# A change to a kernel

A Trainium2 kernel in raw Bass. Each change is traced through the code before it is run; then its result is given, and at the end why.

## The inputs

From the reference program:

~~~python
D_MODEL = 1024
BATCH = 1
SEQ = 1024
DEPTH = 2
DEC_BATCH = 1
DEC_SEQ = 512
PAST_LEN = 128
GRID_W = 64
NA_HEADS = 8
NA_HEAD_DIM = 64
NA_WIN_ROWS = 8
NA_WIN_COLS = 16
NA_W = NA_HEADS * NA_HEAD_DIM
CONV_CH = 512
CONV_WIDTH = 31
MLA_HEADS = 8
MLA_NOPE = 64
MLA_ROPE = 32
MLA_V = 64
Q_LORA = 256
KV_LORA = 128
ROPE_THETA = 10000.0
ATTN_BLOCK = 128
MLA_W = MLA_HEADS * MLA_V
FNET_GROUPS = 4
FNET_GROUP_DIM = 128
FNET_W = FNET_GROUPS * FNET_GROUP_DIM
PLE_DIM = 256
EPS = 1e-6
N_EVEN = (DEPTH + 1) // 2
N_ODD = DEPTH // 2
EVEN_SPLITS = (NA_W, NA_W, NA_W, NA_W, CONV_CH, CONV_CH, CONV_CH)
ODD_SPLITS = (Q_LORA, KV_LORA, MLA_ROPE, MLA_W, FNET_W, FNET_W)
EVEN_IN = sum(EVEN_SPLITS)
ODD_IN = sum(ODD_SPLITS)
kernel_name = "hybrid_natten_conformer_mla_fnet_encoder"
_drawn_inputs = setup_inputs
def setup_inputs(seed: int = 0) -> dict:
    key = jax.random.key(seed)
    ks = jax.random.split(key, 24)
    f32 = jnp.float32
    def nrm(k, shape, fan_in):
        return jax.random.normal(k, shape, f32) * (fan_in ** -0.5)
    def gain(k, shape):
        return 1.0 + 0.02 * jax.random.normal(k, shape, f32)
    return {
        "x_prompt": jax.random.normal(ks[0], (BATCH, SEQ, D_MODEL), f32),
        "x_sample": jax.random.normal(ks[1], (DEC_BATCH, DEC_SEQ, D_MODEL), f32),
        "p_prompt": jax.random.normal(ks[2], (DEPTH, BATCH, SEQ, PLE_DIM), f32),
        "p_sample": jax.random.normal(ks[3], (DEPTH, DEC_BATCH, DEC_SEQ, PLE_DIM), f32),
        "g_pre": gain(ks[4], (DEPTH, D_MODEL)),
        "g_post": gain(ks[5], (DEPTH, D_MODEL)),
        "w_ple": nrm(ks[6], (DEPTH, PLE_DIM, D_MODEL), PLE_DIM),
        "w_ple_gate": nrm(ks[7], (DEPTH, D_MODEL, D_MODEL), D_MODEL),
        "w_in_e": nrm(ks[8], (N_EVEN, D_MODEL, EVEN_IN), D_MODEL),
        "rpb": 0.1 * jax.random.normal(ks[9], (N_EVEN, NA_HEADS, 2 * NA_WIN_ROWS - 1, 2 * NA_WIN_COLS - 1), f32),
        "dw_w": nrm(ks[10], (N_EVEN, CONV_WIDTH, CONV_CH), CONV_WIDTH),
        "dw_b": 0.02 * jax.random.normal(ks[11], (N_EVEN, CONV_CH), f32),
        "cln_g": gain(ks[12], (N_EVEN, CONV_CH)),
        "cln_b": 0.02 * jax.random.normal(ks[13], (N_EVEN, CONV_CH), f32),
        "w_out_e": nrm(ks[14], (N_EVEN, NA_W + CONV_CH, D_MODEL), NA_W + CONV_CH),
        "w_in_o": nrm(ks[15], (N_ODD, D_MODEL, ODD_IN), D_MODEL),
        "q_norm_g": gain(ks[16], (N_ODD, Q_LORA)),
        "kv_norm_g": gain(ks[17], (N_ODD, KV_LORA)),
        "w_uq": nrm(ks[18], (N_ODD, Q_LORA, MLA_HEADS * (MLA_NOPE + MLA_ROPE)), Q_LORA),
        "w_ukv": nrm(ks[19], (N_ODD, KV_LORA, MLA_HEADS * (MLA_NOPE + MLA_V)), KV_LORA),
        "w_out_o": nrm(ks[20], (N_ODD, MLA_W + FNET_W, D_MODEL), MLA_W + FNET_W),
    }
def setup_inputs(seed=0):
    import zlib
    import numpy as np
    out = dict(_drawn_inputs(seed))
    spreads = {}
    factors = {'g_post': 2.951,
     'rpb': 3.265,
     'cln_g': 3.467,
     'cln_b': 3.714,
     'q_norm_g': 8.0,
     'kv_norm_g': 8.0}
    for name, (base, spread) in spreads.items():
        noise = np.random.default_rng([zlib.crc32(name.encode()), seed]).standard_normal(out[name].shape)
        drawn = base * np.exp(spread * noise) if base else spread * noise
        out[name] = __import__('jax').numpy.asarray(drawn.astype(out[name].dtype))
    for name, factor in factors.items():
        out[name] = (out[name] * factor).astype(out[name].dtype)
    return out
~~~

## The kernel

This version passes the check below. Parts that the changes do not touch are left out, as marked.

~~~python
import math
from contextlib import ExitStack
import concourse.bass as bass
from concourse import mybir
import numpy as np
F32 = mybir.dt.float32
F32R = mybir.dt.float32r
ALU = mybir.AluOpType
ACT = mybir.ActivationFunctionType
AX = mybir.AxisListType
P = 128
D = 1024
SEQS = (1024, 512)
TOK = sum(SEQS)
# ... lines 15 to 19 left out
DH = 64
ROPE = 32
# ... lines 22 to 38 left out
class Ctx:
# ... lines 40 to 54 left out
    def sem(self, name):
        s = self.nc.alloc_semaphore(name=name)
        self.sems.append(s)
        return s
# ... lines 59 to 83 left out
    def sb(self, name, shape, dt=F32):
        return self.stack.enter_context(self.nc.sbuf_tensor(name, shape, dt))
# ... lines 86 to 93 left out
    def sb(self, name, shape, dt=F32):
        off = -(-self.at // 32) * 32
        self.at = off + 4 * math.prod(shape[1:])
        return self.nc.alloc_sbuf_tensor_at(name, list(shape), dt, offset=off)
# ... lines 98 to 109 left out
    hi = g.W[0][:, pair % 2, off:off + QCOLS]
    lo = g.W[1][:, pair % 2, off:off + QCOLS]
# ... lines 112 to 167 left out
def in_even(g, na, os):
    nc = g.nc
    names = ["u0", "u1", "q", "v", "k", "ga", "gb"]
    sb = g.region(g.after_rows).sb
# ... lines 172 to 198 left out
    ps = st.enter_context(nc.psum_tensor("ie_ps", [P, 6, HALF], F32))
    ps_n = st.enter_context(nc.psum_tensor("ie_ps_n", [P, 2, HALF], F32))
# ... lines 201 to 275 left out
    def _(sp):
# ... lines 277 to 287 left out
        for t in range(4):
            load_x(t)
            if t == 1:
                sp.dma_start(g.ident[:], g.c_ident).then_inc(ident_in, 16)
# ... lines 292 to 378 left out
    def _(act):
# ... lines 380 to 402 left out
        for u, kd in enumerate(kinds):
# ... lines 404 to 427 left out
            else:
# ... lines 429 to 431 left out
                dst = stage_hi[:, s % 4].bitcast(F32) if kd == "v" else stage_hi[:, s % 4]
                act.activation(by_tile(n, dst), from_rows(n, ps[:, u % 6]), ACT.Copy, scale=SCALE[n]).then_inc(ev_act, 1)
    @g.cur.vector
    def _(dve):
# ... lines 436 to 486 left out
        def low_unit(u):
# ... lines 488 to 491 left out
            dst, src = by_tile(n, stage[:, sl]), from_rows(n, ps[:, u % 6])
# ... lines 493 to 534 left out
    def _(pe):
        def conv_rows(t):
# ... lines 537 to 539 left out
            for c in range(4):
                tr = pe.transpose(ps_n[:, t % 2, c * P:(c + 1) * P], cin[:, t % 2, c * P:(c + 1) * P], g.ident[:])
            tr.then_inc(conv_t, 1)
        def turn_group(v):
# ... lines 544 to 547 left out
            for j in range(4):
                tr = pe.transpose(turned_at(v)[:, j * P:(j + 1) * P], x_at(4 * b + j)[:, k * P:(k + 1) * P], g.ident[:])
            tr.then_inc(htr, 1)
# ... lines 551 to 562 left out
        for i, n in enumerate(names):
            project(g, pe, n, n[0] in "uqk", U_FIRST if i == 0 else U_ORDER if i == 1 else FM_ORDER, ps, 12 * i, before, mm_done, 6,
                    step=step if i == 0 else None)
    st.close()
# ... lines 567 to 573 stand in the diff
    def __getitem__(self, name):
        return self.sems[name]
    def give(self, eng, *names):
        for n in names:
            if self.CREDIT[n]:
                eng.sem_inc(self[n], self.CREDIT[n])
    def wait(self, eng, name, count):
        eng.wait_ge(self[name], count + self.CREDIT[name])
J = 2 * NT
DRAIN = 10
def pair_loop(eng, body, drain=None):
    body(0, range(J), lambda i: 0 <= i < J)
    with eng.Fori(1, HEADS // 2) as pair:
        body(pair * 2, range(J), lambda i: True)
    for step in range(J, J + DRAIN):
# ... lines 589 to 612 stand in the diff
W0 = (0, 8, 24, 32)
COLTYPE = (0, 1, 1, 2)
NA_T = 12
NA_U = 6
# ... lines 617 to 620 left out
class EvenHeads:
    def __init__(self, g):
# ... lines 623 to 625 left out
        self.T = e[:, 1536:3840].rearrange("p (b a k) -> p b a k", b=2, a=3)
        self.v_raw = e[:, 3840:5376].rearrange("p (w d) -> p w d", d=DH)
        self.rowm = e[:, 5376:6144].rearrange("p (b k) -> p b k", b=2)
        self.K = g.W[0][:, 1, 0:TOK]
# ... lines 630 to 638 stand in the diff
    def load_first_rows(self, sp):
        self.load_rows(sp, 0)
        sp.dma_start(self.rowm.rearrange("p b k -> p (b k)"), self.g.c_rowm).then_inc(self.rowm_in, 16)
# ... lines 642 to 648 stand in the diff
        load_head(self.g, sp, 0, self.K, self.Q1, self.Q2, self.qk_in)
    def clear_first(self, dve, mm_done, used):
        dve.wait_ge(mm_done, used)
        for q in (self.Q2, self.odd_Q2):
            dve.memset(q.bitcast(F32), 0.0).then_inc(self.zeroed, 1)
    def first_table(self, pool):
        pool.wait_ge(self.xt_in, 16)
        pool.wait_ge(self.rowm_in, 16)
        for b in range(2):
            row_masked(pool, self.T[:, b], self.xt, self.rowm, b).then_inc(self.tabled, 1)
# ... lines 659 to 663 left out
def row_masked(pool, dst, xt, rowm, b):
    return pool.tensor_tensor(dst, xt[:, :, P * (1 - b):P * (4 - b)],
                              rowm[:, b].rearrange("p (a k) -> p a k", a=1).broadcast_to([P, 3, 384]), ALU.add)
def natten(g, even, rows, os):
    nc = g.nc
    with ExitStack() as st:
        region = g.region(g.base)
        sb = lambda name, shape, dt=F32: region.sb("na_" + name, shape, dt)
# ... lines 672 to 678 stand in the diff
        vraw = sb("v_raw", [P, 24, P])
        V = sb("v", [P, 2, 24, P], F32R)
        S = sb("s", [P, 3, 384])
        mins, tick = sb("min", [P, 3]), sb("tick", [P, 3])
        sums, rinv = sb("sums", [P, NA_U, 2]), sb("rinv", [P, 2, 2])
        PT = [sb("pt_hi", [P, 2, 6, P], F32R), sb("pt_lo", [P, 2, 6, P], F32R)]
        pv_sb = sb("pv", [P, 2, 256])
        out = sb("out", [P, 2, NT, P])
        ps_s = st.enter_context(nc.psum_tensor("na_ps_s", [P, 2, HALF], F32))
        ps_t = st.enter_context(nc.psum_tensor("na_ps_t", [P, 2, 2, HALF], F32))
        ps_pv = st.enter_context(nc.psum_tensor("na_ps_pv", [P, HALF], F32))
        ps_back = st.enter_context(nc.psum_tensor("na_ps_back", [P, HALF], F32))
# ... lines 691 to 702 stand in the diff
        def chunks(u):
            return 3 if prompt(u) else 2
        @g.block("natten").sync
        def _(sp):
            def load_qk(h):
                if h >= 2:
                    sp.wait_ge(scored, NA_T * (h - 1))
                load_head(g, sp, h, K[h % 2], Q1[h % 2], Q2[h % 2], qk_in[h % 2])
            def load_xt(h):
# ... lines 712 to 714 left out
                sp.dma_start(xt[h % 2].rearrange("p a k -> p (a k)"), g.xt3[h]).then_inc(xt_in[h % 2], 16)
            def load_v(hp):
# ... lines 717 to 719 left out
                for w in range(4):
                    sp.dma_start(vraw[:, 6 * w:6 * w + 6, cols],
                                 g.v.rearrange("c r b d -> (c r) b d")[4 * W0[w]:4 * W0[w] + P, :, hp * P:(hp + 1) * P][:, :, cols]).then_inc(v_in, 16)
            def store(hp):
                sp.wait_ge(normed, 2 * NA_U * (hp + 1))
                for b in range(NB):
                    sp.dma_start(g.attn[0].rearrange("(b r m c) d -> b c r m d", b=NB, r=8, m=4)[b, :, :, :, hp * P:(hp + 1) * P],
                                 out[:, hp % 2, 4 * b:4 * b + 4]).then_inc(attn_out[hp % 2], 16)
# ... lines 728 to 754 left out
            for i in range(2):
                sp.wait_ge(attn_out[i], 16 * NB * HEADS // 4)
        @g.cur.gpsimd
        def _(pool):
            def table(h):
                s = h % 2
                pool.wait_ge(xt_in[s], 16 * (h // 2 + 1))
                if h >= 2:
                    pool.wait_ge(minned, NA_T * (h - 1))
                for b in range(2):
                    row_masked(pool, T[s][:, b], xt[s], rowm, b).then_inc(tabled, 1)
            def split_v(h):
                s = h % 2
                raw = vraw[:, :, s * DH:s * DH + DH] if h else even.v_raw
                if h == 0:
                    pool.wait_ge(even.v_in, 64)
                    pool.wait_ge(*projected)
                else:
                    pool.wait_ge(v_in, 64 * (h // 2 + 1))
                if h >= 2:
                    pool.wait_ge(weighed, NA_U * (h - 1))
# ... lines 776 to 794 left out
        def _(pe):
            def scores(j):
                h, i = j // NA_T, j % NA_T
                s, (b, cb), n = h % 2, NA_TILE[i], NA_KEYS[i]
                if i == 0:
                    pe.wait_ge(qk_in[s], QK_IN * (h // 2 + 1))
# ... lines 801 to 806 left out
                dst = ps_s[:, j % 2, 0:P * n].rearrange("p (r k) -> p r k", k=P)
                pe.matmul(dst, Q1[s][:, q:q + P], keys, start=True, stop=False)
                pe.matmul(dst, Q2[s][:, q:q + P], keys, start=False, stop=True).then_inc(scored, 1)
            def turn(j):
# ... lines 811 to 816 left out
                for c in range(chunks(u)):
                    tr = pe.transpose(ps_t[:, u % 2, a, c * P:(c + 1) * P], S[:, j % 3, c * P:(c + 1) * P], g.ident[:])
                tr.then_inc(turned, 1)
            def weigh(u):
# ... lines 821 to 826 left out
                if u >= 1:
                    pe.wait_ge(copied, u)
                else:
                    pe.wait_ge(*g.in_even_normed)
                if prompt(u):
                    both = ps_pv[:, 0:256].rearrange("p (a q) -> p a q", a=2)
# ... lines 833 to 835 left out
                    for part in range(2):
                        pe.matmul(ps_pv[:, 0:P], v(cw, 0), PT[part][:, u % 2, 0], start=False, stop=False, skip_group_check=True)
                        mm = pe.matmul(ps_pv[:, P:2 * P], v(cw, 3), PT[part][:, u % 2, 5], start=False, stop=part == 1, skip_group_check=True)
                else:
                    for a in range(2):
                        for part in range(2):
                            for c in range(2):
                                mm = pe.matmul(ps_pv[:, a * P:(a + 1) * P], v(2 * i + a, 4 + c), PT[part][:, u % 2, 2 * a + c],
                                               start=a + part + c == 0, stop=part + c == 2, skip_group_check=True)
# ... lines 845 to 857 stand in the diff
                        scores(2 * u + a)
                    if 0 <= u - 1 < NPAIRS:
                        turn(2 * (u - 1) + a)
                if 0 <= u - 3 < NPAIRS:
# ... lines 862 to 865 left out
        def _(act):
            def exp(j):
                act.wait_ge(minned, j + 1)
                n = P * NA_KEYS[j % NA_T]
                act.activation(S[:, j % 3, 0:n], S[:, j % 3, 0:n], ACT.Exp, bias=mins[:, j % 3:j % 3 + 1], scale=-1.0,
                               accum_out=sums[:, j // 2 % NA_U, j % 2:j % 2 + 1]).then_inc(exped, 1)
            def high(u):
                act.wait_ge(turned, 2 * u + 2)
                if u >= 2:
                    act.wait_ge(weighed, u - 1)
                n = chunks(u) * P
                act.copy(PT[0][:, u % 2, 0:2 * chunks(u)].rearrange("p (a c) k -> p a (c k)", a=2), ps_t[:, u % 2, :, 0:n]).then_inc(hi, 1)
            def copy(u):
                act.wait_ge(weighed, u + 1)
                if u >= 2:
                    act.wait_ge(back, u - 1)
                act.copy(pv_sb[:, u % 2], ps_pv[:, 0:256]).then_inc(copied, 1)
# ... lines 883 to 891 left out
        def _(dve):
            def minimum(j):
                h, i = j // NA_T, j % NA_T
                s, (b, cb), n = h % 2, NA_TILE[i], NA_KEYS[i]
                if i == 0:
                    dve.wait_ge(xt_in[s], 16 * (h // 2 + 1))
# ... lines 898 to 907 left out
                at = lambda part: PT[part][:, u % 2, 0:2 * chunks(u)].rearrange("p (a c) k -> p a (c k)", a=2)
                dve.tensor_tensor(at(1), ps_t[:, u % 2, :, 0:n], at(0).bitcast(F32), ALU.subtract).then_inc(lo, 1)
            def norm(u):
                h, i = u // NA_U, u % NA_U
# ... lines 912 to 918 stand in the diff
                    for done in g.in_even_stored:
# ... lines 920 to 926 stand in the diff
                for a in range(2):
                    if u < NPAIRS:
                        minimum(2 * u + a)
                if 0 <= u - 2 < NPAIRS:
# ... lines 931 to 934 left out
def rows_turned(pe, src, dst, ident, n):
    for k in range(n):
        tr = pe.transpose(dst[:, k * P:(k + 1) * P], src[:, k * P:(k + 1) * P], ident)
    return tr
class OutRows:
# ... lines 940 to 944 left out
        before = len(g.sems)
        sem = lambda n: g.sem(f"op{l}_{n}")
        self.rows_in = [sem("rows_in0"), sem("rows_in1")]
        self.side_in = [sem(f"side_in{i}") for i in range(4)]
        self.hi, self.lo = sem("hi"), sem("lo")
# ... lines 950 to 955 left out
    def load_side(self, sp, t):
        if self.l:
            dst, src = self.side(t).rearrange("p (c t) -> p c t", c=4), self.g.dmix[:, :, t * P:(t + 1) * P].rearrange("c p t -> p c t")
        else:
            dst, src = self.side(t), tiles_of(self.g.gate_b, t)
        sp.dma_start(dst, src).then_inc(self.side_in[t % 4], 16)
# ... lines 962 to 996 left out
        sem = lambda n: g.sem(pre + n)
        self.w_in, self.w_split = sem("pw_in"), sem("pw_split")
        self.p_in, self.p_split, self.mm = [sem("pp_in0"), sem("pp_in1")], sem("pp_split"), sem("ple_mm")
# ... lines 1000 to 1008 left out
        hi, lo = self.w[c]
# ... lines 1010 to 1014 left out
        hi, lo = [x[:, u % 2] for x in self.p]
# ... lines 1016 to 1024 left out
def out_proj(g, l, rows, ple):
# ... lines 1026 to 1028 left out
    with ExitStack() as st:
        inb, rows_in, side_in, hi, lo = rows.inb, rows.rows_in, rows.side_in, rows.hi, rows.lo
        mix = g.region(rows.end).sb(pre + "mix", [P, 2, HALF])
        region = g.region(rows.end + 8 * D)
        sb = lambda name, shape, dt=F32: region.sb(pre + name, shape, dt)
# ... lines 1034 to 1037 left out
        ps = st.enter_context(nc.psum_tensor(pre + "ps", [P, 8, HALF], F32))
        sem = lambda n: g.sem(pre + n)
# ... lines 1040 to 1213 left out
        def _(pe):
# ... lines 1215 to 1224 left out
            def turn_side(t):
# ... lines 1226 to 1230 left out
                rows_turned(pe, rows.side(t), half_at("side", t), g.ident[:], 4).then_inc(turned, 1)
# ... lines 1232 to 1236 left out
            def turn_main(t):
# ... lines 1238 to 1240 left out
                rows_turned(pe, mix[:, t % 2], half_at("main", t), g.ident[:], 4).then_inc(turned, 1)
# ... lines 1242 to 1255 left out
            for step in range(NT + 2):
# ... lines 1257 to 1262 left out
                if step >= 2:
# ... lines 1264 to 1269 left out
                    rows_turned(pe, inb[:, t % 2, 2:4].rearrange("p a c -> p (a c)"), full_at(t), g.ident[:], 8).then_inc(turned, 1)
        g.end()
def gate(g, l, ple, od, spent):
    nc = g.nc
    pre = f"gt{l}_"
    dst = g.x2 if l == 0 else g.y
    with ExitStack() as st:
        region = g.region(OP_ROWS)
        sb = lambda name, shape, dt=F32: region.sb(pre + name, shape, dt)
# ... lines 1279 to 1286 left out
        ps = st.enter_context(nc.psum_tensor(pre + "ps", [P, 2, HALF], F32))
        ps_t = st.enter_context(nc.psum_tensor(pre + "ps_t", [P, 2, D], F32))
        sem = lambda n: g.sem(pre + n)
        rows_in, gpre_in, x2a_in = [sem(f"rows_in{i}") for i in range(3)], sem("gpre_in"), [sem("x2a_in0"), sem("x2a_in1")]
        mm_done, tanhed, x2_rows, squared, pooled = sem("mm"), sem("tanhed"), sem("x2_rows"), sem("squared"), sem("pooled")
        stored = [sem(f"stored{i}") for i in range(3)]
        h_rows, turned, copied = sem("h_rows"), sem("turned"), sem("copied")
# ... lines 1294 to 1475 left out
        self.L = [g.region(g.base + 30720 * i).sb(f"la_{n}_part", [P, 3, TOK], F32R) for i, n in enumerate(("hi", "lo"))]
# ... lines 1477 to 1485 left out
        self.S = {"S2": at(73728, "s2", 4, HTOK), "S4": at(86016, "s4", 4, HTOK), "S3": at(98304, "s3", 4, HTOK)}
# ... lines 1487 to 1492 left out
        sem = lambda n: g.nc.alloc_semaphore(name="io_" + n)
        self.hi, self.lo, self.mm = sem("hi"), sem("lo"), sem("mm")
# ... lines 1495 to 1527 left out
class OddSums:
# ... lines 1529 to 1552 left out
    def store(self, sp, s):
        group, k = divmod(s, 4)
        sp.wait_ge(self.summed, 4 * (s + 1))
        dst = self.g.odd_sums[group, :, :, k * HALF:(k + 1) * HALF].rearrange("t p c -> p t c")
# ... lines 1557 to 1560 left out
def in_odd(g, od):
# ... lines 1562 to 1567 left out
    ps = st.enter_context(nc.psum_tensor("io_ps", [P, 6, HALF], F32))
    ps_t = st.enter_context(nc.psum_tensor("io_ps_t", [P, 2, HALF], F32))
    junk = ps_t[:, 0]
    sem = lambda n: g.sem("io_" + n)
    copied, taken, tanhed, gated, squared, pooled, latent_ops = (
        sem("copied"), sem("taken"), sem("tanhed"), sem("gated"), sem("squared"), sem("pooled"), sem("latent_ops"))
    consts_in, turned, hi, kr_copied = sem("consts_in"), sem("turned"), sem("lat_hi"), sem("kr_copied")
    sums = {n: sem("sum_" + n) for n in ("S1", "S2", "S3", "S4")}
    kr_stored, lat_in, stored = [sem(f"kr_stored{i}") for i in range(3)], [sem(f"lat_in{i}") for i in range(4)], [sem(f"stored{i}") for i in range(4)]
    lo, mm_done = la.done, od.mm
# ... lines 1578 to 1881 left out
    def _(pe):
        def turn(t):
# ... lines 1884 to 1889 left out
            for k in range(4):
                n = min(P, LATS - k * P)
                tr = pe.transpose(ps_t[0:n, t % 2, k * P:(k + 1) * P], od.lat[:, t % 4, k * P:k * P + n], g.ident[:])
# ... lines 1893 to 1929 left out
class Operands:
# ... lines 1931 to 1933 left out
        sb = lambda name, shape, dt=F32: region.sb("ml_" + name, shape, dt)
# ... lines 1935 to 1940 left out
        self.prepped = g.sem("ml_prepped")
# ... lines 1942 to 1949 left out
    def prep(self, g, pool, h, s):
# ... lines 1951 to 1958 left out
        pool.tensor_tensor(self.V[:, s, :, DH:P], self.xv[:], self.V[:, s, :, 0:DH].bitcast(F32), ALU.subtract).then_inc(self.prepped, 1)
def latent_fnet(g, la, ml):
# ... lines 1961 to 1965 left out
    qscale = g.region(g.base + 52224).sb("la_qscale", [P, TOK])
# ... lines 1967 to 1970 left out
    dft_ch = g.region(end + 1536).sb("fn_dft_ch", [P, 2 * P])
# ... lines 1972 to 1975 left out
    alt = g.region(g.base + 114048).sb("fn_alt", [1, HALF])
    halves = lambda ap: ap.rearrange("p (r e k) -> p r e k", e=2, k=P)
    Y = [[halves(ml.Q[i][:, 1]) for i in range(2)], [halves(ml.K[1 - i][:, 1]) for i in range(2)]]
    S = g.region(ml.end - 4 * TOK).sb("fn_s", [P, TOK])
# ... lines 1980 to 1982 left out
    ps = st.enter_context(nc.psum_tensor("la_ps", [P, 4, HALF], F32))
    ps_a, ps_b = ps[:, 0:2], ps[:, 2:4]
    L = la.L
    sem = lambda n: g.sem("la_" + n)
    scale_in, mm_done, by_act, by_dve, stored = sem("scale_in"), sem("mm"), sem("by_act"), sem("by_dve"), [sem(f"stored{i}") for i in range(NS)]
    sem = lambda n: g.sem("fn_" + n)
# ... lines 1989 to 2011 left out
    def _(sp):
# ... lines 2013 to 2022 left out
        sp.dma_start(qscale[:], g.c_qscale).then_inc(scale_in, 16)
        load(0)
        sp.dma_start(dft_ch[:], g.c_dft_ch).then_inc(consts_in, 16)
# ... lines 2026 to 2028 left out
        for i, (kind, n) in enumerate(groups):
            evacuated(sp, 3 * i + 2)
            src = stage[i % NS][:]
            if kind == "v":
                dst = g.vv[3 * n * P:(3 * n + 3) * P, :].rearrange("(t p) c -> p t c", p=P)
                src = src.rearrange("p (t c) -> p t c", c=HALF)
            elif kind == "k":
                dst = g.kn[2 * n:2 * n + 2].rearrange("h d t -> (h d) t")
            else:
                dst = g.qs[n]
            sp.dma_start(dst, src).then_inc(stored[i % NS], 16)
# ... lines 2040 to 2043 left out
            if i == 12:
                sp.wait_ge(folded, 3 * FOLDS)
                sp.dma_start(alt[:], g.c_alt).then_inc(alt_in, 16)
# ... lines 2047 to 2069 left out
    def _(dve):
        def fold(c):
# ... lines 2072 to 2081 left out
            for i, (t0, n) in enumerate(SEQ):
                dve.tensor_reduce(fsum[:, c, i], x[:, t0:t0 + n].rearrange("p (s two) -> p two s", two=2), AX.X, ALU.add).then_inc(folded, 1)
# ... lines 2084 to 2109 left out
        for i, (kind, n) in enumerate(groups):
# ... lines 2111 to 2115 left out
            if kind == "q":
                if i >= NS:
                    dve.wait_ge(stored[i % NS], 16 * (i // NS))
                for j in range(3):
# ... lines 2120 to 2122 left out
                    dve.tensor_tensor(stage[i % NS][:, cols], ps[:, u % 4], qscale[:, cols], ALU.mult).then_inc(by_dve, 1)
# ... lines 2124 to 2194 left out
    def _(pe):
# ... lines 2196 to 2213 left out
        def tokens(c, i, e):
# ... lines 2215 to 2222 left out
            dst, done = ((ps_a, a_mm), (ps_b, b_mm))[e]
# ... lines 2224 to 2273 left out
        for c in range(NGR):
# ... lines 2275 to 2282 left out
            pe.matmul(ps_half[:, 0:2], dft_ch[:, 0:P], falt[:, c], start=True, stop=True).then_inc(half_mm, 1)
# ... lines 2284 to 2294 left out
def mla(g, ml, bl, wb):
    nc = g.nc
    with ExitStack() as st:
        region = g.region(ml.end)
        sb = lambda name, shape, dt=F32: region.sb("mla_" + name, shape, dt)
        S = sb("s", [P, 2, 2 * HALF])
        mins = sb("min", [P, 3])
        sums, rinv = sb("sums", [P, NG, 2]), sb("rinv", [P, 2, 2])
        PT = [sb("pt_hi", [P, 2, 8, 256], F32R), sb("pt_lo", [P, 2, 8, 256], F32R)]
        pv_sb = sb("pv", [P, 2, 256])
        out = sb("out", [P, NT, HALF])
        ps_s = st.enter_context(nc.psum_tensor("mla_ps_s", [P, 2, 2 * HALF], F32))
# ... lines 2307 to 2313 stand in the diff
        LAST_STEPS = (-3, -2, -1, 0, 1, 2, 3)
# ... lines 2315 to 2327 stand in the diff
            wb.load_raw(sp, 0)
            for h in range(2, HEADS):
                sp.wait_ge(ml.prepped, h * ml.PREPS)
                ml.load(g, sp, h, slice(h * DH, (h + 1) * DH))
# ... lines 2332 to 2338 left out
            for w in range(4):
                if w == 1:
                    pl.wait(sp, "weighed", (HEADS - 1) * NG)
# ... lines 2342 to 2348 left out
        def _(pool):
            for h in range(1, HEADS):
                pl.wait(pool, "weighed", (h - 1) * NG)
# ... lines 2352 to 2357 left out
        def _(pe):
            pl.give(pe, "turned", "weighed", "back")
            pe.wait_ge(*g.fnet_half)
            def scores(h, j):
                t, s = j % NT, j // NT
                if t == 0:
                    pe.wait_ge(ml.prepped, h * ml.PREPS + (s + 1) * ml.PREPS)
                pl.wait(pe, "exped", h * NT + (j - 1))
# ... lines 2366 to 2370 left out
                mm.then_inc(pl["scored"], 1)
            def turn(h, j, b):
                if b == 0:
                    pl.wait(pe, "exped", h * NT + (j + 1))
                q = bat(j) + b
                pl.wait(pe, "lo", h * nb + (q - 1))
                for i in range(4):
                    tr = pe.transpose(ps_t[:, q % 2, i * P:(i + 1) * P], S[:, j % 2, (4 * b + i) * P:(4 * b + i + 1) * P], g.ident[:])
                tr.then_inc(pl["turned"], 1)
            def weigh(h, q, half):
                if half == 0:
                    pl.wait(pe, "lo", h * nb + bat(2 * q + 2))
                    pl.wait(pe, "copied", h * NG + q)
                k0, n = KEYS[2 * q % NT]
                for c in range(half * n // 2, (half + 1) * n // 2):
                    for part in range(2):
                        mm = pe.matmul(ps_pv[:, 0:256], ml.V[:, q // NG % 2, k0 + c], PT[part][:, q % 2, c],
                                       start=c + part == 0, stop=c + part == n)
                if half:
                    mm.then_inc(pl["weighed"], 1)
            def body(h, steps, live):
                for step in steps:
# ... lines 2393 to 2400 left out
                    if step % 2 and live(step - 7):
                        pe_back(pe, h * NG, (step - 7) // 2)
            pair_loop(pe, body)
        @g.cur.scalar
        def _(act):
            pl.give(act, "copied", "exped")
            def exp(h, j):
                pl.wait(act, "minned", h * NT + (j + 1))
                w = KEYS[j % NT][1] * P
                act.activation(S[:, j % 2, 0:w], ps_s[:, j % 2, 0:w], ACT.Exp, bias=mins[:, j % 3:j % 3 + 1], scale=-1.0,
                               accum_out=sums[:, j % NT // 2, j % 2:j % 2 + 1]).then_inc(pl["exped"], 1)
            def hi(h, j):
                if j % 2 == 0:
                    pl.wait(act, "weighed", h * NG + (j // 2 - 1))
# ... lines 2415 to 2417 left out
                for b in range(ML_BATCHES[j % NT]):
                    q = bat(j) + b
                    pl.wait(act, "turned", h * nb + (q + 1))
                    act.copy(PT[0][:, j // 2 % 2, 4 * b:4 * b + 4, j % 2 * P:(j % 2 + 1) * P],
                             ps_t[:, q % 2].rearrange("p (c k) -> p c k", k=P)).then_inc(pl["hi"], 1)
            LAST = HEADS * NT
            for step in range(LAST + DRAIN):
                if 0 <= step - 2 < LAST:
                    hi(0, step - 2)
                if step % 2 and 0 <= step - 5 < LAST:
                    act_copy(act, 0, (step - 5) // 2)
# ... lines 2429 to 2431 left out
                    wb.high(act, W_HIGH[step])
                if step == LAST + 4:
                    act.wait_ge(ml.prepped, HEADS * ml.PREPS)
                    for N in range(AHEAD):
                        bl.high(act, N)
        @g.cur.vector
        def _(dve):
            pl.give(dve, "lo", "normed")
            def minimum(h, j):
                pl.wait(dve, "scored", h * NT + (j + 1))
                dve.tensor_reduce(mins[:, j % 3:j % 3 + 1], ps_s[:, j % 2, 0:KEYS[j % NT][1] * P], AX.X, ALU.min).then_inc(pl["minned"], 1)
            def lo(h, j):
                for b in range(ML_BATCHES[j % NT]):
                    q = bat(j) + b
                    pl.wait(dve, "hi", h * nb + (q + 1))
                    at = lambda part: PT[part][:, j // 2 % 2, 4 * b:4 * b + 4, j % 2 * P:(j % 2 + 1) * P]
                    dve.tensor_tensor(at(1), ps_t[:, q % 2].rearrange("p (c k) -> p c k", k=P), at(0).bitcast(F32),
                                      ALU.subtract).then_inc(pl["lo"], 1)
            def body(h, steps, live):
                for step in steps:
                    if live(step):
                        minimum(h, step)
                    if step % 2 == 0 and live(step - 8):
                        q = (step - 8) // 2
                        dst = out[:, 2 * (q % NG):2 * (q % NG) + 2, bass.ds(h * DH + q // NG * DH, DH)]
                        dve_invert(dve, h * NG, q)
                        dve_norm(dve, h * NG, q, dst)
# ... lines 2459 to 2470 left out
NU = 7 * HT
RING, AHEAD = 6, 5
X1_STEP = [32, 33, 34, 36, 37, 38, 42, 43, 44, 46, 47, 48]
class Blocks:
    def __init__(self, g):
# ... lines 2476 to 2489 left out
        sem = lambda n: g.sem("bl_" + n)
        self.side_in, self.main_copied, self.copied = [sem("side_in0"), sem("side_in1")], sem("main_copied"), sem("copied")
        self.hi, self.lo, self.mm = sem("hi"), sem("lo"), sem("mm")
        self.sums = {n: sem("sum_" + n) for n in ("S1", "S2", "S3", "S4")}
# ... lines 2494 to 2509 left out
    def wait_rows(self, eng, m, half, k, j):
        if m:
            eng.wait_ge(self.copied, half * HT + j + 1)
# ... lines 2513 to 2516 left out
    def wait_source(self, eng, N):
        m, j, name = self.name(N)
        if name in self.sums:
            eng.wait_ge(self.sums[name], HT * m + j + 1)
# ... lines 2521 to 2534 left out
    def sum_s3(self, eng, m, j):
        eng.wait_ge(self.lo, self.entry(m, "A11", j) + 1)
        self.wait_rows(eng, m, 1, 0, j)
        eng.tensor_tensor(self.row(0, 0, j), self.row(0, 0, j), self.row(1, 0, j), ALU.subtract).then_inc(self.sums["S3"], 1)
    def sum_s2(self, eng, m, j):
        eng.wait_ge(self.sums["S3"], HT * m + j + 1)
# ... lines 2541 to 2543 left out
        eng.tensor_tensor(self.s2(m, j), self.row(1, 1, j), self.row(0, 0, j), ALU.subtract).then_inc(self.sums["S2"], 1)
    def sum_s1(self, eng, m, j):
        eng.wait_ge(self.sums["S3"], HT * m + j + 1)
        self.wait_rows(eng, m, 1, 1, j)
        eng.tensor_tensor(self.row(1, 0, j), self.row(1, 0, j), self.row(1, 1, j), ALU.add).then_inc(self.sums["S1"], 1)
    def sum_s4(self, eng, m, j):
        eng.wait_ge(self.lo, self.entry(m, "A12", j) + 1)
        eng.wait_ge(self.sums["S2"], HT * m + j + 1)
        eng.tensor_tensor(self.row(0, 1, j), self.row(0, 1, j), self.s2(m, j), ALU.subtract).then_inc(self.sums["S4"], 1)
# ... lines 2553 to 2557 left out
        sem = lambda n: g.sem("wb_" + n)
        self.raw_in, self.summed, self.hi, self.lo = sem("raw_in"), sem("summed"), sem("hi"), sem("lo")
# ... lines 2560 to 2620 left out
def out_and_gate(g, bl, wb):
# ... lines 2622 to 2624 left out
    with ExitStack() as st:
        ps_e = st.enter_context(nc.psum_tensor("og_ps_e", [P, 2, HALF], F32))
        ps = st.enter_context(nc.psum_tensor("og_ps", [P, 4, HALF], F32))
        ps_t = st.enter_context(nc.psum_tensor("og_ps_t", [P, 2, HALF], F32))
        turned_at = lambda t: (ps_t if t >= HT or t % 2 else ps_e)[:].rearrange("p a c -> p (a c)")
        sem = lambda n: g.sem("og_" + n)
# ... lines 2631 to 2763 left out
        def _(act):
# ... lines 2765 to 2767 left out
            def copy_rows(t):
                act.wait_ge(turned, t + 1)
                act.copy(bl.raw[:, :, :, t * P:(t + 1) * P].rearrange("p k e c -> p e k c"),
                         turned_at(t).rearrange("p (e k c) -> p e k c", e=2, c=P)).then_inc(bl.copied, 1)
# ... lines 2772 to 2787 left out
            for N in range(N_ALL + 1):
# ... lines 2789 to 2797 left out
                if N < HT or NU <= N < NU + HT or NU + 2 * HT <= N < NU + 3 * HT:
# ... lines 2799 to 2801 left out
                    dst = bl.u[:, N] if N < HT else bl.o11[:, N - NU] if N < NU + HT else saved(N - NU - 2 * HT)
                    act.copy(dst, ps[:, N % 4]).then_inc(u_copied, 1)
# ... lines 2804 to 2810 left out
        def _(dve):
# ... lines 2812 to 2854 left out
            def consume_gate(n):
# ... lines 2856 to 2863 left out
                elif i == 4:
                    dve.wait_ge(gate_taken, gate_count(3, j))
                    dve.wait_ge(bl.lo, bl.entry(1, "S2", j) + 1)
                    dve.wait_ge(bl.sums["S4"], HT + j + 1)
# ... lines 2868 to 2915 left out
        def _(pe):
# ... lines 2917 to 2941 left out
            def turn_main(t):
# ... lines 2943 to 2945 left out
                rows_turned(pe, bl.mix[:, t % 2], ps_t[:, t % 2], g.ident[:], 4).then_inc(main_turned, 1)
            def turn_x1(t):
                pe.wait_ge(x1_rows, 4 * (t + 1))
                if t >= HT:
                    pe.wait_ge(bl.copied, t)
                elif t >= 2:
                    pe.wait_ge(bl.copied, t - 1)
                else:
                    pe.wait_ge(bl.main_copied, NT)
                rows_turned(pe, bl.x[:, t % 3], turned_at(t), g.ident[:], 8).then_inc(turned, 1)
            def embedding(e):
                c = UNITS[e][1]
                if e < 2:
                    pe.wait_ge(bl.copied, HT - 1)
# ... lines 2960 to 2976 left out
        g.end()
def build(nc, io, phases=99):
    with ExitStack() as stack:
        g = Ctx(nc, stack)
# ... lines 2981 to 2988 stand in the diff
        g.raw_rounded = g.region(raw_at).sb("w_raw_rounded", [P, 2, QCOLS], F32R)
        g.raw_tiles = g.region(raw_at).sb("w_raw_tiles", [P, 4, HALF])
        g.ident = g.sb("ident", [P, P])
        g.zero = g.sb("zero", [P, 1])
# ... lines 2993 to 3008 left out
        def even_layer():
            even, os = EvenHeads(g), OddSums(g)
            in_even(g, even, os)
            rows = OutRows(g, 0)
            natten(g, even, rows, os)
# ... lines 3014 to 3028 left out
def lay_out(inputs):
    f = {k: np.ascontiguousarray(np.asarray(v)) for k, v in inputs.items()}
    chunks = lambda w: w.reshape(-1, P, w.shape[-1]).transpose(1, 0, 2).reshape(P, -1)
    def pair(*parts):
        a = np.concatenate([chunks(x) for x in parts], axis=1)
        return np.concatenate([a, np.zeros((P, PAIRCOLS - a.shape[1]), np.float32)], axis=1)
    p_fm = np.concatenate([f["p_prompt"][:, 0], f["p_sample"][:, 0]], 1).reshape(2, NT, P, PLE // P, P).transpose(0, 1, 4, 3, 2)
# ... lines 3036 to 3039 left out
    swap = lambda w: np.concatenate([w[..., ROPE // 2:], w[..., :ROPE // 2]], -1)
    uq = f["w_uq"][0].reshape(256, HEADS, DH + ROPE)
    uq = np.concatenate([uq, swap(uq[..., DH:])], -1).reshape(256, HEADS * P)
# ... lines 3043 to 3045 left out
    by = {
        "u0": pair(np.concatenate(ublk(0) + ublk(1), 1)), "u1": pair(np.concatenate(ublk(2) + ublk(3), 1)),
        "q": pair(q), "v": pair(v), "k": pair(k), "ga": pair(ga), "gb": pair(gb),
        "lat": pair(np.concatenate([cq, ckv, kr, swap(kr), np.zeros((D, 64), np.float32)], 1)),
# ... lines 3050 to 3056 left out
    def dft(n, fn):
        a = np.arange(n // 2)
        return (fn(2 * np.pi * (np.outer(a, a) % n) / n) * 0.5 / np.sqrt(n * P)).astype(np.float32)
# ... lines 3060 to 3062 left out
    dft_ch = np.concatenate([np.cos(a), -np.sin(a)], 1).astype(np.float32)
    alt = (1.0 - 2.0 * (np.arange(HALF) % 2))[None]
    pos = np.concatenate([np.arange(s, dtype=np.float32) for s in SEQS])
    inv = (np.float32(10000.0) ** (-np.arange(0, ROPE, 2, dtype=np.float32) / np.float32(ROPE))).astype(np.float32)
    ang = pos[:, None] * inv[None, :]
    cos, sin = np.cos(ang).astype(np.float32), np.sin(ang).astype(np.float32)
    rope_k = np.concatenate([cos, cos, -sin, sin], 1).reshape(NT, P, 2 * ROPE).transpose(1, 0, 2)
    c = np.float32((DH + ROPE) ** -0.5)
    qscale = np.full((P, TOK), -c, np.float32)
    qscale[DH:] = -c * np.concatenate([cos, cos, -sin, sin], 1).T
    qc, qr = np.arange(P) // 8, np.arange(P) % 8
    xt3 = np.full((HEADS, P, 3, 16, 32), -BIG, np.float32)
    for ct, cb in ((0, 0), (1, 1), (2, 3)):
# ... lines 3076 to 3083 left out
        xt3[:, :, ct] = np.where((known[:, :, None] & inside[:, None, :])[None], taken, np.float32(-BIG))
    xt3 = xt3.reshape(HEADS, P, 3, 4, 4, 32).transpose(0, 1, 2, 3, 5, 4)
    rowm = np.zeros((P, 2, 3, 32, 4), np.float32)
    for b in range(2):
        first = np.clip(8 * b + qr - 4, 0, 8)
        key = 4 * b + np.arange(12)
        taken = (key[None] >= first[:, None]) & (key[None] < first[:, None] + 8)
        rowm[:, b] = np.where(taken, np.float32(0.0), np.float32(-BIG)).reshape(P, 3, 1, 4)
    dw = np.concatenate([f["dw_w"][0].T, f["dw_b"][0][:, None]], 1).reshape(4, P, TAPS + 1).transpose(1, 0, 2)
    cols = lambda v: v.reshape(-1, P).T
    arrays = {
# ... lines 3095 to 3101 stand in the diff
        "dw": dw, "xt3": xt3.reshape(HEADS, P, 1536), "c_rowm": rowm.reshape(P, 768),
        "c_rope_k": rope_k, "c_qscale": qscale, "c_dft_ch": dft_ch, "c_alt": alt,
    }
    return {k: np.ascontiguousarray(v, np.float32) for k, v in arrays.items()}
def kernel(**inputs):
# ... lines 3107 to 3110 left out
    io = {n: nc.dram_tensor(n, a.shape, F32, kind="ExternalInput").ap() for n, a in arrays.items()}
    io["y"] = nc.dram_tensor("y", (TOK, D), F32, kind="ExternalOutput").ap()
    build(nc, io)
    y = run(nc, [arrays], core_ids=[0]).results[0]["y"]
    return y[:SEQS[0]][None], y[SEQS[0]:][None]
~~~

## The check

Each version is built for the chip and then run in the instruction-level simulator with its race detector on. The run must end, and the outputs must be finite and agree with the reference within bounds. A version can fail by a data race, a semaphore race, a deadlock, NaN or inf, wrong values, a read of memory that it has not written, or a refusal by the build. The simulator fills memory that was never written with NaN and refuses most reads of bytes that still belong to an earlier tile.

## Change 1, to the kernel above

~~~diff
--- before.py
+++ after.py
@@ -567,7 +567,7 @@
 NG = NT // 2
 class Pipeline:
     CREDITS = {"scored": 0, "minned": 2, "exped": 0, "turned": 3, "hi": 0, "lo": 2, "weighed": NG + 1,
-              "copied": 1, "back": 2, "inverted": 0, "normed": 1, "prepped": 1}
+              "copied": 1, "back": 2, "inverted": 0, "joined": 0, "normed": 1, "prepped": 1}
     def __init__(self, g, name, **credits):
         self.CREDIT = {**self.CREDITS, **credits}
         self.sems = {n: g.sem(f"{name}_{n}") for n in self.CREDIT}
@@ -589,24 +589,29 @@
         body(HEADS - 2, [step], lambda i: i < J)
         if drain:
             drain(step)
-def attention_tail(g, pl, ps_pv, ps_back, pv_sb, sums, rinv, fold, fold_in):
+def halves(ps_back):
+    return ps_back[:, 0:2 * P].rearrange("p (a t d) -> p a d t", a=2, t=2)
+def added(ps_back):
+    return ps_back[:, 2 * P:3 * P].rearrange("p (a d) -> p a d", a=2)
+def attention_tail(g, pl, ps_pv, ps_back, pv_sb, sums, rinv):
     def act_copy(act, h6, q):
         pl.wait(act, "weighed", h6 + q + 1)
         pl.wait(act, "back", h6 + q - 1)
         act.copy(pv_sb[:, q % 2], ps_pv[:, 0:256]).then_inc(pl["copied"], 1)
     def pe_back(pe, h6, q):
-        pe.wait_ge(fold_in, 16)
         pl.wait(pe, "copied", h6 + q + 1)
         pl.wait(pe, "normed", h6 + q)
         for a in range(2):
-            mm = pe.matmul(ps_back[:, a * DH:(a + 1) * DH], pv_sb[:, q % 2, a * P:(a + 1) * P], fold[:], start=True, stop=True)
-        mm.then_inc(pl["back"], 1)
+            tr = pe.transpose(ps_back[:, a * P:(a + 1) * P], pv_sb[:, q % 2, a * P:(a + 1) * P], g.ident[:])
+        tr.then_inc(pl["back"], 1)
     def dve_invert(dve, h6, q):
         dve.reciprocal(rinv[:, q % 2], sums[:, q % NG]).then_inc(pl["inverted"], 1)
     def dve_norm(dve, h6, q, dst):
         pl.wait(dve, "back", h6 + q + 1)
+        dve.tensor_reduce(added(ps_back), halves(ps_back), AX.X, ALU.add).then_inc(pl["joined"], 1)
         pl.wait(dve, "inverted", h6 + q + 1)
-        dve.tensor_tensor(dst, ps_back[:, 0:P].rearrange("p (a d) -> p a d", a=2),
+        pl.wait(dve, "joined", h6 + q + 1)
+        dve.tensor_tensor(dst, added(ps_back),
                           rinv[:, q % 2].rearrange("p (a o) -> p a o", o=1).broadcast_to([P, 2, DH]),
                           ALU.mult).then_inc(pl["normed"], 1)
     return act_copy, pe_back, dve_invert, dve_norm
@@ -630,9 +635,8 @@
         self.Q1 = g.W[0][:, 1, TOK:2 * TOK]
         self.Q2 = g.W[1][:, 1, 0:TOK]
         self.odd_Q2 = g.W[1][:, 1, PAIRCOLS - TOK:PAIRCOLS]
-        self.fold = e[:, 6144:6144 + DH]
         sem = lambda n: g.sem("na_" + n)
-        self.qk_in, self.xt_in, self.v_in, self.rowm_in, self.fold_in = sem("qk_in0"), sem("xt_in0"), sem("v_in0"), sem("rowm_in"), sem("fold_in")
+        self.qk_in, self.xt_in, self.v_in, self.rowm_in = sem("qk_in0"), sem("xt_in0"), sem("v_in0"), sem("rowm_in")
         self.zeroed, self.tabled = sem("zeroed0"), sem("tabled0")
     def load_rows(self, sp, h):
         sp.dma_start(self.xt.rearrange("p a k -> p (a k)"), self.g.xt3[h]).then_inc(self.xt_in, 16)
@@ -642,7 +646,6 @@
         for w in range(4):
             sp.dma_start(self.v_raw[:, 6 * w:6 * w + 6],
                          self.g.v.rearrange("c r b d -> (c r) b d")[4 * W0[w]:4 * W0[w] + P, :, 0:DH]).then_inc(self.v_in, 16)
-        sp.dma_start(self.fold, self.g.c_fold).then_inc(self.fold_in, 16)
     def load_first_heads(self, sp, mm_done, used):
         sp.wait_ge(mm_done, used)
         sp.wait_ge(self.zeroed, 2)
@@ -672,7 +675,6 @@
         rowm = even.rowm
         xt = [even.xt, sb("xt", [P, 3, 512])[:]]
         T = [even.T, sb("table", [P, 2, 3, 384])[:]]
-        fold = even.fold
         Q1 = [even.Q1, sb("q_hi", [P, TOK], F32R)[:]]
         Q2 = [even.Q2, even.odd_Q2]
         K = [even.K, sb("k", [P, TOK], F32R)[:]]
@@ -691,12 +693,13 @@
         sem = lambda n: g.sem("na_" + n)
         qk_in, xt_in = [even.qk_in, sem("qk_in1")], [even.xt_in, sem("xt_in1")]
         QK_IN = 16 * 3
-        v_in, fold_in, attn_out = sem("v_in"), even.fold_in, [sem("attn_out0"), sem("attn_out1")]
+        v_in, attn_out = sem("v_in"), [sem("attn_out0"), sem("attn_out1")]
         tabled, vsplit = sem("tabled"), sem("vsplit")
         first_tabled = even.tabled
         projected = g.in_even_mm(84)
         scored, minned, exped, turned = sem("scored"), sem("minned"), sem("exped"), sem("turned")
-        hi, lo, weighed, copied, back, inverted, normed = [sem(n) for n in ("hi", "lo", "weighed", "copied", "back", "inverted", "normed")]
+        hi, lo, weighed, copied, back, joined, inverted, normed = [
+            sem(n) for n in ("hi", "lo", "weighed", "copied", "back", "joined", "inverted", "normed")]
         NTILES, NPAIRS = HEADS * NA_T, HEADS * NA_U
         def prompt(u):
             return u % NA_U >= 2
@@ -845,13 +848,11 @@
                 mm.then_inc(weighed, 1)
             def turn_back(u):
                 pe.wait_ge(copied, u + 1)
-                if u == 0:
-                    pe.wait_ge(fold_in, 16)
-                else:
+                if u >= 1:
                     pe.wait_ge(normed, u)
                 for a in range(2):
-                    mm = pe.matmul(ps_back[:, a * DH:(a + 1) * DH], pv_sb[:, u % 2, a * P:(a + 1) * P], fold[:], start=True, stop=True)
-                mm.then_inc(back, 1)
+                    tr = pe.transpose(ps_back[:, a * P:(a + 1) * P], pv_sb[:, u % 2, a * P:(a + 1) * P], g.ident[:])
+                tr.then_inc(back, 1)
             for u in range(NPAIRS + 4):
                 for a in range(2):
                     if u < NPAIRS:
@@ -912,7 +913,9 @@
                 hp = h // 2
                 dve.reciprocal(rinv[:, u % 2], sums[:, u % NA_U]).then_inc(inverted, 1)
                 dve.wait_ge(back, u + 1)
+                dve.tensor_reduce(added(ps_back), halves(ps_back), AX.X, ALU.add).then_inc(joined, 1)
                 dve.wait_ge(inverted, u + 1)
+                dve.wait_ge(joined, u + 1)
                 if hp >= 2 and h % 2 == 0 and i == 0:
                     dve.wait_ge(attn_out[hp % 2], 16 * NB * (hp // 2))
                 if u == 0:
@@ -920,7 +923,7 @@
                         dve.wait_ge(*done)
                 t0, t1 = NA_QPOS[2 * i], NA_QPOS[2 * i + 1]
                 dve.tensor_tensor(out[:, hp % 2, t0:t1 + 1:t1 - t0, h % 2 * DH:h % 2 * DH + DH],
-                                  ps_back[:, 0:P].rearrange("p (a d) -> p a d", a=2),
+                                  added(ps_back),
                                   rinv[:, u % 2].rearrange("p (a o) -> p a o", o=1).broadcast_to([P, 2, DH]),
                                   ALU.mult).then_inc(normed, 1)
             for u in range(NPAIRS + 4):
@@ -2307,7 +2310,6 @@
         ps_t = st.enter_context(nc.psum_tensor("mla_ps_t", [P, 2, HALF], F32))
         ps_pv = st.enter_context(nc.psum_tensor("mla_ps_pv", [P, HALF], F32))
         ps_back = st.enter_context(nc.psum_tensor("mla_ps_back", [P, HALF], F32))
-        fold, fold_in = sb("fold", [P, DH]), g.sem("mla_fold_in")
         pl = Pipeline(g, "mla", minned=0, exped=2)
         CHUNKS = {2: range(5), 3: range(5, 10), 4: range(10, 14), 6: range(14, 21), 7: range(21, 28)}
         STEPS = (-3, -2, -1, 0, 3, 4, 5)
@@ -2315,13 +2317,12 @@
         W_HIGH = {NT * h + (LAST_STEPS if h == HEADS - 1 else STEPS)[i]: p for h, c in CHUNKS.items() for i, p in enumerate(c)}
         g.attn_rows = out
         g.wait_attn = lambda eng, q: pl.wait(eng, "normed", (HEADS - 1) * NG + q)
-        act_copy, pe_back, dve_invert, dve_norm = attention_tail(g, pl, ps_pv, ps_back, pv_sb, sums, rinv, fold, fold_in)
+        act_copy, pe_back, dve_invert, dve_norm = attention_tail(g, pl, ps_pv, ps_back, pv_sb, sums, rinv)
         nb = sum(ML_BATCHES)
         def bat(j):
             return nb * (j // NT) + sum(ML_BATCHES[:j % NT])
         @g.block("mla").sync
         def _(sp):
-            sp.dma_start(fold[:], g.c_fold).then_inc(fold_in, 16)
             sp.wait_ge(ml.prepped, ml.PREPS)
             ml.load(g, sp, 1, slice(DH, 2 * DH))
             sp.wait_ge(*g.fnet_mm)
@@ -2981,8 +2982,8 @@
         g.x, g.y, g.wall, g.dw, g.xt3, g.cln = (io[n] for n in ("x", "y", "wall", "dw", "xt3", "cln"))
         g.lat_g, g.p_fm, g.w_ple = io["lat_g"], io["p_fm"], io["w_ple"]
         g.g_pre_cols, g.g_pre_row, g.g_post = io["g_pre_cols"], io["g_pre_row"], io["g_post"]
-        g.c_ident, g.c_fold, g.c_rowm, g.c_rope_k, g.c_qscale, g.c_dft_ch, g.c_alt = (
-            io["c_" + n] for n in ("ident", "fold", "rowm", "rope_k", "qscale", "dft_ch", "alt"))
+        g.c_ident, g.c_rowm, g.c_rope_k, g.c_qscale, g.c_dft_ch, g.c_alt = (
+            io["c_" + n] for n in ("ident", "rowm", "rope_k", "qscale", "dft_ch", "alt"))
         g.dram()
         raw_at = -(-nc.sbuf_base // 32) * 32
         g.raw = g.sb("w_raw", [P, 2, QCOLS])
@@ -3095,7 +3096,7 @@
         "p_fm": p_fm.reshape(2, NT, P, PLE), "w_ple": w_ple.reshape(2, P, 2, 2 * HALF),
         "x": np.concatenate([f["x_prompt"][0], f["x_sample"][0]], 0),
         "wall": np.stack([by[n] for n in WALL]),
-        "c_ident": np.eye(P, dtype=np.float32), "c_fold": np.concatenate([np.eye(DH), np.eye(DH)], 0),
+        "c_ident": np.eye(P, dtype=np.float32),
         "g_pre_cols": cols(f["g_pre"][0]), "g_pre_row": f["g_pre"][1:2], "g_post": f["g_post"],
         "cln": np.stack([f["cln_g"][0], f["cln_b"][0]]),
         "lat_g": np.concatenate([cols(f["q_norm_g"][0]), cols(f["kv_norm_g"][0])], 1),
~~~

### Trace

1. Hunks in diff order.
- `CREDITS` gains `"joined": 0`, so each `Pipeline` gains one semaphore.
- `halves` and `added` become module functions over `ps_back`. `attention_tail` loses `fold` and `fold_in`. `pe_back` does two transposes. `dve_norm` gains a `tensor_reduce`, an increment and a wait.
- `EvenHeads` loses the view `e[:, 6144:6208]`, the semaphore `fold_in` and one DMA.
- `natten` loses `fold` and `fold_in` and gains `joined`. `turn_back` becomes transposes. `norm` gains the reduce, increment and wait, and multiplies from `added(ps_back)`.
- `mla` loses `sb("fold")`, `mla_fold_in` and the first SP DMA.
- `build` and `lay_out` lose `c_fold`.

2. Arithmetic. The old matmul used `pv_sb[:, q % 2, a * P:(a + 1) * P]` as stationary and two stacked 64x64 identities as moving. It gave out[q, d] = pv[d, q] + pv[64 + d, q]. The new transpose puts pv[p, q] at partition q, column a*128 + p. In `halves`, `"p (a t d) -> p a d t"` with a=2, t=2 gives d=64, so column = 128a + 64t + d. Reducing the innermost t gives pv[d, q] + pv[64 + d, q]. The order of a is preserved, and the values match.

3. Shapes and banks. `ps_back` is `[P, HALF]` fp32. HALF is 512, as `half_at` turned by four 128-column transposes indicates, so it is one 2 KiB bank. Transposes fill columns 0:256 and `added` occupies 256:384, all below 512. The reduce takes [128, 2, 64, 2] and writes [128, 2, 64]. The multiply takes [128, 2, 64], the same shape as the old `ps_back[:, 0:P]` view and as `rinv` broadcast. No source and destination columns overlap.

4. Operand legality. The Trainium skill's PSUM page lets VectorE write 4-byte dtypes and allows at most one PSUM tensor input. The reduce has one PSUM input and a PSUM fp32 output. The multiply has `added(ps_back)` in PSUM and `rinv` in SBUF. The transposes have fp32 `pv_sb` and fp32 `g.ident`, and `turn` in both attention phases already takes `g.ident[:]` with fp32 `S`. The reduce input has three free dims with steps 128, 1 and 64. The accumulation is in fp32, so low precision does not arise.

5. Does the second transpose spoil the first? With `first_mm` it would clear bits of the bank, but not data. Nothing accumulates in `ps_back`, and columns 256:384 are written only by VectorE and read only by VectorE. Bit state is therefore irrelevant to the value read.

6. Is every byte of `pv_sb` read by the transposes defined? `act.copy(pv_sb[:, u % 2], ps_pv[:, 0:256])` writes 256 columns on all 128 partitions. The old matmul contracted all 128 partitions as well. PE waits `copied` at u + 1 first.

7. Natten, u = 0. PE waits copied >= 1, transposes twice, and the second adds back = 1. VectorE does the reciprocal, waits back >= 1, reduces (joined = 1), then waits inverted >= 1 and joined >= 1, and multiplies (normed = 1). The read-after-write from reduce to multiply on one engine is the case the Trainium skill's VectorE page warns of, since DRAIN alone does not make it safe. `dve.wait_ge(joined, u + 1)` stands between them.
   Is the single increment on the last transpose enough for both? Matmuls complete in program order on TensorE, so it covers a = 0 too.

8. Natten, u = 1 and u = 47. PE waits normed >= 1 before overwriting 0:256. Multiply 0 was issued only after joined = 1, so reduce 0 had finished reading. Reduce 1 writes 256:384, which multiply 0 read: normed = 1 leads to PE's transposes, back = 2, then VectorE's wait. That orders the write after the read by completion. At u = 47 the waits are normed >= 47, back >= 48, joined >= 48, and exactly 48 joined increments exist. PE and VectorE never share this bank in time, since PE enters only after the multiply.

9. MLA counts. `normed` has credit 1, given by VectorE. For q = 0, `pl.wait(pe, "normed", 0)` needs 1, met by the credit. For q = 1 it needs 2, the credit plus one multiply. `joined` has credit 0: q = 0 waits 1. In the pair loop a middle head, h = 2, q = 0, has h6 = 12, so it waits joined >= 13 after 12 earlier increments and its own. The last of 48 waits 48. Across an odd head, the count is continuous. The increment precedes its wait on the same queue and depends only on `back`, so no cycle forms.

10. Does another increment serve the new waits? Only the new reduce increments `joined` in each phase. Like `inverted`, it is made through `g.sem`, so it follows whatever clearing the list has. The population is unchanged: two `fold_in` semaphores leave and two `joined` enter, provided the one printed `Pipeline` is the only one.

11. Removed `fold_in` waits. They guarded the fold DMA. Did they also order PE against something else? In natten `weigh(0)` carries `pe.wait_ge(*g.in_even_normed)` and stands before `turn_back(0)`, with copied >= 1 following. In mla, `pe.wait_ge(*g.fnet_half)` opens the queue. The fold DMA was first on SP in mla and had no wait of its own there.

12. Widening within the bank: do columns 128:384 expose an older reader? In natten the eight banks put `ps_back` over `ie_ps_n`'s second half, whose norm work the `in_even_normed` wait guards; the unit of bank conflict is the bank and quadrant, whatever the columns, and the old matmul already entered these. At the far end, out phases write this bank over the columns `norm` used before, and the reduce finishes before `normed`. The exact waits there are left out, but any that cover the multiply cover the reduce.

13. Identity availability: `ident_in` is loaded in the first block and PE transposes with it throughout `in_even`. No DMA rewrites it in printed code.

14. Names and space. `latent_fnet` binds its own local `halves`, which does not affect `natten` or `attention_tail`. The call and definition of `attention_tail` both drop two arguments. `joined` is defined in `natten` before use, and the list order matches its seven names plus one. `c_fold` leaves both the array dict and the `build` tuple, with seven names on each side. SBUF only shrinks; mla's `fold` was allocated after `out`, so no printed buffer moves.

15. Weighing. The riskiest access is the multiply reading `added(ps_back)` straight after the reduce, closed by `dve.wait_ge(joined, u + 1)` and `pl.wait(dve, "joined", h6 + q + 1)`. The next is the reduce overwriting the previous sum, closed through `normed` and `back`. The residue is an unseen use of a removed name or a builder limit on the reduce's pattern. The forecast is a pass.

Verdict before the run: it passes the check (chance of passing: 90 in 100).

### Result

The version passed the check. It also gave the right result on a Trainium2 chip.

## Why change 1 passed

A near version failed with a data race:

~~~text
PsumBankConflict: PSUM bank conflict (core 0): PE WRITE(na_ps_back) and the earlier DVE READ(na_ps_back) both use PSUM bank 7, partitions 0-31, and nothing orders them: the earlier instruction is DVE instruction #384 and engine PE is only synchronized with DVE instructions through #383.
Prior Instruction I-6257 : DVE TensorTensor wait:S[ie_stored3]>=192 out=[dt.float32@na_out_4058_set+1024:[[3072, 128], [128, 2], [1, 64]]] in=[dt.float32@na_ps_back_set+256:[[512, 128], [1, 128]], dt.float32@na_rinv_4054_set:[[4, 128], [1, 2], [0, 64]]] op=AluOpType.mult  update:S[na_normed]++1
[cut]
~~~

From that version to this one:

~~~diff
--- before.py
+++ after.py
@@ -568,5 +568,5 @@
 class Pipeline:
     CREDITS = {"scored": 0, "minned": 2, "exped": 0, "turned": 3, "hi": 0, "lo": 2, "weighed": NG + 1,
-              "copied": 1, "back": 2, "inverted": 0, "joined": 1, "normed": 1, "prepped": 1}
+              "copied": 1, "back": 2, "inverted": 0, "joined": 0, "normed": 1, "prepped": 1}
     def __init__(self, g, name, **credits):
         self.CREDIT = {**self.CREDITS, **credits}
@@ -601,5 +601,5 @@
     def pe_back(pe, h6, q):
         pl.wait(pe, "copied", h6 + q + 1)
-        pl.wait(pe, "joined", h6 + q)
+        pl.wait(pe, "normed", h6 + q)
         for a in range(2):
             tr = pe.transpose(ps_back[:, a * P:(a + 1) * P], pv_sb[:, q % 2, a * P:(a + 1) * P], g.ident[:])
@@ -850,5 +850,5 @@
                 pe.wait_ge(copied, u + 1)
                 if u >= 1:
-                    pe.wait_ge(joined, u)
+                    pe.wait_ge(normed, u)
                 for a in range(2):
                     tr = pe.transpose(ps_back[:, a * P:(a + 1) * P], pv_sb[:, u % 2, a * P:(a + 1) * P], g.ident[:])
@@ -2438,5 +2438,5 @@
         @g.cur.vector
         def _(dve):
-            pl.give(dve, "lo", "joined", "normed")
+            pl.give(dve, "lo", "normed")
             def minimum(h, j):
                 pl.wait(dve, "scored", h * NT + (j + 1))
~~~

The delicate point is that `ps_back` now has two VectorE readers per unit. The `tensor_reduce` reads columns 0:256 and writes 256:384, and the `tensor_tensor` then reads 256:384. PE must not begin the next unit's transposes until the second reader has finished.

`pe.wait_ge(normed, u)` ensures this in natten, because `normed` is incremented by the multiply. `pl.wait(pe, "normed", h6 + q)` does it in mla.

The near version waited on `joined`, which the reduce increments. Its message names DVE #384, a TensorTensor reading `na_ps_back` at offset 256 and updating `na_normed`, with PE synchronized only through #383, which is likely the reduce. The wait on `ie_stored3` points to unit 0, so the PE write is likely a transpose of unit 1.

Those transposes write columns 0:256 and the multiply reads 256:384, so no bytes overlap. The conflict is over bank 7. The PSUM skill page gives the deciding rule: two engines are to be kept apart by bank and quadrant, not by address, and the hardware does not arbitrate. The mla form of the fault is not run separately.

Between reduce and multiply, `dve.wait_ge(joined, u + 1)` supplies the semaphore that the VectorE page asks for in a same-engine read-after-write. The version was also right on a chip.

The trace in hindsight. Step 8 decided it: it took PE's entry to the bank from `normed` and stated that PE "enters only after the multiply", which is exactly the order the near version lost. Step 7 closed the reduce-to-multiply dependency.

Step 14 is false in "with seven names on each side": the tuple after the change has six, ident, rowm, rope_k, qscale, dft_ch and alt. Nothing rested on it.

Step 3 inferred HALF as 512; the message's partition step of 512 for `na_ps_back` supports it. Step 12 put `ps_back` in the last of eight banks, and the message prints bank 7. Its remark on the out phases rested on left-out waits, and step 10 on there being one `Pipeline`; the pass settles that neither breaks the check.

To carry over. When a step that consumes a PSUM tile is split in two on one engine, check that the producer's wait for reuse counts the last instruction touching that bank and quadrant, even if its columns differ from those to be rewritten.
